# A change to a kernel

A Trainium2 kernel in raw Bass. Each change is traced through the code before it is run; then its result is given, and at the end why.

## The inputs

From the reference program:

~~~python
D_MODEL = 1024
BATCH = 1
SEQ = 512
DEPTH = 2
GRID_W = 64
CTX_LEN = 256
N_EVEN = (DEPTH + 1) // 2
N_ODD = DEPTH // 2
EPS = 1e-6
ROPE_THETA = 10000.0
CONV_K = 5
Q_BLOCK = 128
DN_HEADS = 8
DN_DK = 128
DN_DV = 128
DN_CHUNK = 64
SSD_HEADS = 16
SSD_HEAD_DIM = 64
SSD_GROUPS = 2
SSD_STATE = 128
SSD_CHUNK = 128
SSD_INNER = SSD_HEADS * SSD_HEAD_DIM
DA_HEADS = 8
DA_DIM = 64
MLA_HEADS = 8
MLA_Q_RANK = 512
MLA_KV_RANK = 256
MLA_NOPE = 128
MLA_ROPE = 64
MLA_V = 128
FFN_HIDDEN = ((8 * D_MODEL + 3 * 256 - 1) // (3 * 256)) * 256
DN_QK = DN_HEADS * DN_DK
DN_VW = DN_HEADS * DN_DV
SSD_BC = SSD_GROUPS * SSD_STATE
EV_CONV = 2 * DN_QK + DN_VW + SSD_INNER + 2 * SSD_BC
EV_GATE = DN_VW + SSD_INNER
EV_SMALL = 4 * DN_HEADS + 2 * SSD_HEADS
EV_IN = EV_CONV + EV_GATE + EV_SMALL
EV_CONV_SPLITS = [DN_QK, 2 * DN_QK, 2 * DN_QK + DN_VW, 2 * DN_QK + DN_VW + SSD_INNER, 2 * DN_QK + DN_VW + SSD_INNER + SSD_BC]
EV_MIX = DN_VW + SSD_INNER
DA_QK = DA_HEADS * 2 * DA_DIM
~~~

The reference program's inputs, by name, type and shape:

~~~text
x: float32 [1, 512, 1024]
c: float32 [1, 1024]
ctx: float32 [1, 256, 1024]
c_ctx: float32 [1024]
ada_w: float32 [2, 1024, 6144]
ada_b: float32 [2, 6144]
norm_mix: float32 [2, 1024]
norm_ffn: float32 [2, 1024]
ffn_w_in: float32 [2, 1024, 5632]
ffn_w_out: float32 [2, 2816, 1024]
ev_w_in: float32 [1, 1024, 6720]
ev_conv_w: float32 [1, 5, 4608]
ev_conv_b: float32 [1, 4608]
dn_a_log: float32 [1, 2, 8]
dn_dt_bias: float32 [1, 2, 8]
dn_norm: float32 [1, 128]
ssd_a_log: float32 [1, 2, 16]
ssd_dt_bias: float32 [1, 2, 16]
ssd_d: float32 [1, 16]
ssd_norm: float32 [1, 1024]
ev_w_out: float32 [1, 2048, 1024]
od_w_in: float32 [1, 1024, 3904]
da_q_norm: float32 [1, 64]
da_k_norm: float32 [1, 64]
da_lambda: float32 [1, 4, 64]
da_sub_norm: float32 [1, 128]
mla_q_a_norm: float32 [1, 512]
mla_w_uq: float32 [1, 512, 1536]
mla_kv_a_norm: float32 [1, 256]
mla_w_ukv: float32 [1, 256, 2048]
mla_q_norm: float32 [1, 192]
mla_k_norm: float32 [1, 192]
od_w_out: float32 [1, 2048, 1024]
~~~

## The kernel

This version passes the check below. Parts that the changes do not touch are left out, as marked.

~~~python
import math
from contextlib import ExitStack
import numpy as np
import concourse.bass as bass
from concourse import mybir
P = 128
D = 1024
KD = D // P
LAT = 512
CTX = 256
T = LAT + CTX
NT = T // P
# ... lines 13 to 96 left out
    table, slab, use, chunk = {}, 0, 0, 0
# ... lines 98 to 121 left out
SQUARED0 = {r: sum(len(SQUARED[x]) for x in range(1, r)) for r in (1, 2, 3)}
ADDED = {r: [(k, parts) for k, parts in SQUARED[r] if 0 < k < KD - 1] for r in (1, 2, 3)}
ADDED0 = {r: sum(len(ADDED[x]) for x in range(1, r)) for r in (1, 2, 3)}
SPLIT0 = {r: sum(KD - WHOLE[x] for x in range(1, r)) for r in (1, 2, 3)}
NORM_OF = {1: (0, 3, V_NFFN), 2: (1, 0, V_NMIX + 8), 3: (1, 3, V_NFFN + 8)}
SHARED = {"dn_oq": ("graw_in", 16), "out_done": ("x_in0", 16), "kr_in": ("x_in2", 16), "un_hi": ("rstd_ln", 1), "un_lo": ("rstd_done", 1), "uh0": ("sd_in0", 48), "uh1": ("sd_in1", 48), "dn_z": ("gate_exp", 4), "dn_w": ("edges", 6),
# ... lines 128 to 137 left out
          "at_x": ("un_rot", 21), "at_m": ("un_add", 21), "at_s": ("un_ss", 37), "at_r": ("un_rec", 37),
# ... lines 139 to 175 left out
def slabs(a):
    S = schedule()
    out = np.zeros((sum(n for name, (_, n, _, _) in S.items()), P, 2048), np.float32)
# ... lines 179 to 190 left out
    for layer in range(2):
        fi, fo = by_row(a["ffn_w_in"][layer]).reshape(P, KD, 2, HIDDEN), by_row(a["ffn_w_out"][layer])
        for g, n in enumerate(GROUPS):
            c0 = sum(GROUPS[:g])
# ... lines 195 to 211 left out
def ada_blocks(w):
# ... lines 213 to 217 left out
    rows = np.asarray(w).transpose(0, 2, 1).reshape(48, 2, P, D).transpose(0, 2, 1, 3)
    out = out.reshape(48, P, 2048)
    out[ADA_FIRST:] = rows[ADA_FIRST:].reshape(48 - ADA_FIRST, P, 2048)
    return out
def build(nc, a, out, scr):
# ... lines 223 to 228 left out
    def sig(name):
        name = SHARED[name][0] if name in SHARED else name
        if name not in table:
            table[name] = whole.enter_context(nc.semaphore(name))
        return table[name]
# ... lines 234 to 237 left out
    with whole:
# ... lines 239 to 256 left out
        ps = whole.enter_context(nc.psum_tensor("ps", [P, 8, 512], f32))
# ... lines 258 to 307 left out
            nsq = [tile(st, f"nsq{j}", [T]) for j in range(2)]
            nrs = tile(st, "nrs", [T])
            nmd = [tile(st, f"nmd{j}", [LAT]) for j in range(4)]
            nsl = tile(st, "nsl", [T])
        with ExitStack() as st:
            H1h, H1l = tile(st, "H1h", [KD, LAT], f32r), tile(st, "H1l", [KD, LAT], f32r)
        with ExitStack() as st:
            att = tile(st, "att", [16, LAT])
            Ah, Al = tile(st, "Ah", [16, LAT], f32r), tile(st, "Al", [16, LAT], f32r)
            asq = [tile(st, f"asq{j}", [LAT]) for j in range(2)]
            ars = [tile(st, f"ars{j}", [LAT]) for j in range(2)]
        gemm.close()
        with ExitStack() as st:
            TTs = tile(st, "TTs", [NT, 2, 4, P])
            vtok, ktok = tile(st, "vtok", [NT, 512]), tile(st, "ktok", [NT, 512])
            ATs = tile(st, "ATs", [NT, 2, 4, P])
            dv = tile(st, "dv", [4, T])
            Sall = tile(st, "Sall", [2, 4, P])
            Sst = [Sall[:, d, :, :] for d in range(2)]
            with ExitStack() as s2:
                rr = [tile(s2, f"rr{d}", [4, P]) for d in range(2)]
                vn = [tile(s2, f"vn{d}", [4, P]) for d in range(2)]
                vs = [tile(s2, f"vs{d}", [4, P]) for d in range(2)]
                to = [tile(s2, f"to{d}", [4, P]) for d in range(2)]
            KE = tile(st, "KE", [NT, 4, P])
            KEsys = tile(st, "KEsys", [BS, BS])
            bpad, bsys = tile(st, "bpad", [2, BS]), tile(st, "bsys", [2, BS])
            bsc = tile(st, "bsc", [2, BS])
            ksm, krc, kcol, qcol = (tile(st, n, [BS]) for n in ("ksm", "krc", "kcol", "qcol"))
            osum, orst = tile(st, "osum", [NT, 4]), tile(st, "orst", [NT, 4])
            dq, dk = (tile(st, f"d{n}", [4, T]) for n in "qk")
            dgg = {j: tile(st, f"dgg{j}", [2, NT, 4]) for j in (0, 2, 3, 4)}
            with ExitStack() as s3:
                rhs = [tile(s3, f"rhs{j}", [4, P]) for j in range(8)]
            with ExitStack() as s3:
                Vall = tile(s3, "Vall", [2, BS, BS])
                Wall, WT0c = tile(s3, "Wall", [BS, BS]), tile(s3, "WT0c", [BS, BS])
            with ExitStack() as s3:
                X5 = [tile(s3, f"X5{j}", [4, BS]) for j in range(NT)]
                X6 = [tile(s3, f"X6{j}", [4, 64]) for j in range(2)]
            with ExitStack() as s3:
                zbuf = tile(s3, "zbuf", [4, T])
                xjunk = tile(s3, "xjunk", [2, 4, P])
            KEc = Sall[:, :, :, :].rearrange("p d h n -> p (d h n)").rearrange("p (i s) -> p i s", s=BS)
            Bs = [banks(2 * d, 2, BS * BS).rearrange("p (i n) -> p i n", i=BS) for d in range(2)]
            Wc, WTc = (Wall[:, :, :], KEc), (WT0c[:, :, :], KEsys[:, :, :])
            dsq = TTs[:, 0:3, :, :, :].rearrange("p c d h n -> p (c d h n)").rearrange("p (h t) -> p h t", h=4)
            dout = ktok[:, :, :].rearrange("p c n -> p (c n)").rearrange("p (h t) -> p h t", h=4)
            oacc = dv[:, :, :].rearrange("p h t -> p (h t)").rearrange("p (c h n) -> p c h n", c=NT, h=4)
            R6 = dv[:, :, :].rearrange("p h t -> p (h t)")[:, 0:24 * 64].rearrange("p (s n) -> p s n", n=64)
        def place(name, kb, shape, dt=f32):
            with ExitStack() as st:
                if kb:
                    tile(st, f"{name}_at", [256 * kb])
                return tile(st, name, shape, dt)
        xtok, Btok = place("xtok", 48, [2, NT, 512]), place("Btok", 8, [2, NT, P])
        GM = [place(f"GM{j}", 80 + 4 * j, [8, P]) for j in range(3)]
        sz, szl = ([place(f"{n}{g}", 104 + 12 * g, [4, T], dt) for g in range(2)] for n, dt in (("sz", f32), ("szl", f32r)))
        srhs = [place(f"srhs{j}", 16 * (j // 4) + 2 * (j % 4), [4, P]) for j in range(8)]
        hst = [[place(f"hst{g}{d}", 36 + 4 * g + 2 * d, [512]) for d in range(2)] for g in range(2)]
        sxs = [[place(f"sxs{g}{d}", 24 + 4 * g + 2 * d, [512]) for d in range(2)] for g in range(2)]
        ssq = [place(f"ssq{j}", 140 + 2 * j, [4, P]) for j in range(2)]
        srsb = place("srs", 144, [2, P])
        srs = [srsb[:, j, :] for j in range(2)]
        ecs = [place(f"ecs{j}", 44 + 2 * j, [512]) for j in range(2)]
        cbd = place("cbd", 14, [P + NT * 32])
        cbf, dte = cbd[:, 0:P], cbd[:, P:P + NT * 32].rearrange("p (t n) -> p t n", t=NT)
        grows, heads_of = place("grows", 32, [T], f32r), place("heads_of", 72, [32 * 64], f32r)
        MhL, MhC = place("MhL", 32, [16, LAT], f32r), place("MhC", 80, [16, CTX], f32r)
        MlL, MlC = place("MlL", 64, [8, LAT], f32r), place("MlC", 96, [8, CTX], f32r)
        sx = [xT[:, 4 * g:4 * g + 4, :] for g in range(2)]
# ... lines 379 to 385 stand in the diff
        prb = [place(f"prb{j}", 120 + 6 * j, [2, T]) for j in range(3)]
        pT = [place(f"pT{j}", 109 + 2 * j, [4, P]) for j in range(4)]
        stats = place("stat", 146, [24])
        stat = [stats[:, 8 * j:8 * j + 8] for j in range(3)]
        def phase_begin(eng, k):
            for e in ("pe", "act", "dve", "pool"):
                eng.wait_ge(sig(f"{e}_phase"), k)
        def phase_end(eng, name, n=1):
            eng.drain().then_inc(sig(f"{name}_phase"), n)
        def loop(eng, n, body, first=0):
            if n - 1 > first:
                with eng.Fori(first, n - 1) as i:
                    body(i, False)
            body(n - 1, True)
        class Link:
            def __init__(self, eng, name, start=0):
                self.eng, self.sem, self.n = eng, sig(name), start
            def __call__(self, ins):
                self.n = self.n + 1
                ins.then_inc(self.sem, 1)
                self.eng.wait_ge(self.sem, self.n)
        def wide(t, k=KD, w=256):
            return t[:, 0:k * w].rearrange("p (k n) -> p k n", k=k)
        def load_slab(sp, n, i):
            w = width(n, i)
            sp.wait_ge(sig("slab_lo"), 2 * i + n + 1)
            for x in range(2):
                h = slice(x * w // 2, (x + 1) * w // 2)
                src = a["slabs"][n + 2 * i, :, h] if type(i) is int else \
                    a["slabs"][ds(2 * i + n, 1), :, h].rearrange("a p n -> p (a n)")
                sp.dma_start(raw[n % 2][:, h], src).then_inc(sig(f"slab_in{n % 2}"), 16)
        def width(n, i):
            n = n + 2 * i if type(i) is int else n
            if n == S["lat1"][0] + 3 or S["uq1"][0] <= n < S["ukv1"][0]:
                return 1024
            if S["ukv1"][0] <= n < S["out1"][0]:
                return 512
            return 256 * GROUPS[2] if any(S[f"fo{l}2"][0] <= n < S[f"fo{l}2"][0] + 4 for l in (0, 1)) else 2048
        def hi_slab(act, n, i, before=None):
            w = width(n, i)
            act.wait_ge(sig(f"slab_in{n % 2}"), 32 * i + 32 * (n // 2 + 1))
            if before is not None:
                act.wait_ge(sig("gemm_done"), before)
            nc.scalar.activation(Wh[n % 2][:, 0:w], raw[n % 2][:, 0:w], ACT.Copy).then_inc(sig("slab_hi"), 1)
        def lo_slab(pool, n, i):
            w = width(n, i)
            pool.wait_ge(sig("slab_hi"), 2 * i + n + 1)
            nc.gpsimd.tensor_tensor(Wl[n % 2][:, 0:w], raw[n % 2][:, 0:w], Wh[n % 2][:, 0:w].bitcast(f32),
                                    ALU.subtract).then_inc(sig("slab_lo"), 1)
        scr_p = scr["chunks"].rearrange("m p t -> p m t")
        vscr = scr["values"]
        mix_p = scr["mix"].rearrange("m p t -> p m t")
        def product(pe, pair, use, lhs, rhs, k, w, m=P, order=None, ready=None, cols=None, done="gemm_done", span=None):
            if use is not None:
                pe.wait_ge(sig(f"gemm_evac{pair}"), use + 1)
            for s, c in enumerate(order or range(k)):
                if span and not span[0] <= s < span[1]:
                    continue
                if ready:
                    ready(s)
                for b, at, t0, t1 in cols or ((0, 0, 0, min(w, 512)), (1, 0, 512, w)):
                    if t1 <= t0:
                        continue
                    o = ps[0:m, 2 * pair + b, at:at + t1 - t0]
                    nc.tensor.matmul(o, lhs(c)[0], rhs(c, t0, t1)[0], start=(s == 0), stop=False)
                    nc.tensor.matmul(o, lhs(c)[0], rhs(c, t0, t1)[1], start=False, stop=False)
                    last = nc.tensor.matmul(o, lhs(c)[1], rhs(c, t0, t1)[0], start=False, stop=(s == k - 1))
            return last.then_inc(sig(done), 1) if done else last
        def normed_low(eng, r, x, k):
            eng.wait_ge(sig("nq_ld"), 16 * (r - 1) + 8 * x + k + 1)
        def slab_ready(pe, n, i):
            pe.wait_ge(sig("slab_lo"), 2 * i + n + 3)
        def pe_wide(pe, name, k, hh, hl, w, ready=None, r=None):
# ... lines 459 to 537 left out
        def pe_fo_split(pe):
            n0, ns, u0, c0 = S["fo02"]
            first, n = sum(GROUPS[:2]), GROUPS[2]
# ... lines 541 to 584 left out
        def pe_ada_rows(pe, j, b, arrived):
            pe.wait_ge(sig(f"ada_in{j}"), arrived)
            pe.wait_ge(sig("ada_taken"), b + 1)
            for half in range(2):
                for x in range(4):
                    k = 4 * half + x
                    ins = nc.tensor.matmul(ps[32 * x:32 * x + 32, 4 + j, 0:256], csil[:, k, :], wide(ada[j])[:, k, :],
                                           start=(half == 0), stop=(half == 1), tile_position=(0, 32 * x))
# ... lines 593 to 668 left out
        def block32(x):
            return slice(BS * x, BS * x + BS)
        def pe_deltanet(pe, g):
            for q, c in enumerate(INTRA):
                tc = slice(c * P, (c + 1) * P)
# ... lines 674 to 689 left out
            for q, c in enumerate(INTRA):
                tc = slice(c * P, (c + 1) * P)
# ... lines 692 to 730 left out
            def far(q, c):
# ... lines 732 to 734 left out
                for h in range(4):
                    for d in range(2):
                        near, away = slice(64 * d, 64 * d + 64), slice(64 - 64 * d, 128 - 64 * d)
# ... lines 738 to 740 left out
            def corner(q, c):
# ... lines 742 to 745 left out
                for h in range(4):
                    for d in range(2):
                        near, away = slice(64 * d, 64 * d + 64), slice(64 - 64 * d, 128 - 64 * d)
# ... lines 749 to 776 left out
            for k in range(NT):
                cs = [ORDER[d][k] for d in range(2)]
                if k:
                    for bank, src, name in ((0, dk, "rec_ks"), (2, dq, "rec_qs")):
                        for d in range(2):
                            tc = slice(cs[d] * P, (cs[d] + 1) * P)
                            pe.wait_ge(sig("rec_s"), 10 * g + 2 * (k - 1) + d + 1)
                            if k > 1 and bank == 2:
                                pe.wait_ge(sig("rec_t"), 10 * g + 2 * (k - 2) + d + 1)
                            for h in range(4):
                                ins = nc.tensor.matmul(ps[:, bank + d, h * P:(h + 1) * P], src[:, h, tc], Sst[d][:, h, :],
# ... lines 788 to 847 left out
        def pe_ssd(pe):
            def turned(n):
                g, c = SITEMS[n]
                tc = slice(c * P, (c + 1) * P)
# ... lines 852 to 855 left out
                done = sum(len(x) for slot, x in SFIN.items() if slot + 1 < n - 2)
# ... lines 857 to 877 left out
            def within(n):
# ... lines 879 to 883 left out
                for h in range(8):
                    half = slice(64 * (h % 2), 64 * (h % 2) + 64)
                    ins = nc.tensor.matmul(ps[half, 4, (h // 2) * P:(h // 2 + 1) * P], xtok[:, g, c, h * 64:(h + 1) * 64],
                                           GM[n % 3][:, h, :], start=True, stop=True, tile_position=(0, 64 * (h % 2)))
                ins.then_inc(sig("sd_y"), 1)
            def read(slot, d):
# ... lines 890 to 893 left out
                tc = slice(c * P, (c + 1) * P)
                n = READS.index((g, k, d))
                pe.wait_ge(sig("ss_s"), past("ss_s") + UPDATES.index((g, k - 1, d)) + 1)
                if n:
                    name, count = read_free(slot, d)
                    pe.wait_ge(sig(name), count)
# ... lines 900 to 902 left out
            def spread(slot, d):
# ... lines 904 to 907 left out
                tc = slice(c * P, (c + 1) * P)
# ... lines 909 to 974 left out
        for first, n, w, span, gain, r in ((0, 8, LAT, 64, V_DAQ, 0), (8, 8, T, 64, V_DAK, 1), (36, 1, T, 64, V_MKR, 3),
                                           (16, 8, LAT, P, V_MQN, None), (24, 4, LAT, 64, V_MQR, 2), (28, 8, T, P, V_MKN, None)):
            for m in range(n):
                UNITS.append((first + m, w, span, gain, r, sum(x[4] is not None for x in UNITS)))
        QKV = []
        for name in ("qk1", "lat1", "dv1", "uq1", "ukv1"):
            for i in range(S[name][1]):
                for cc in range(1 if (name, i) == ("lat1", 3) else 2):
                    up = name == "ukv1"
                    m = i // 2 * 2 + cc if up else 2 * i + cc
                    kind = "rows" if name == "dv1" or up and i % 2 else "latent" if name == "lat1" and m < 6 else "unit"
                    QKV.append((name, S[name][0] + i, cc, kind, m if kind != "unit" else sum(x[3] == "unit" for x in QKV),
                                S[name][2] + i, S[name][3] + 2 * i + cc))
        SQUARES = [x for x in QKV if x[3] != "rows"]
        STORED = [x for x in QKV if x[3] != "latent"]
        ROOTS = [x for x in QKV if x[3] == "unit" or x[3] == "latent" and x[4] in (3, 5)]
        def chunk_width(x):
            return UNITS[x[4]][1] if x[3] == "unit" else T if x[3] == "rows" or x[4] >= 4 else LAT
        def latent(t, k):
            at = LAT * min(k, 4) + T * max(k - 4, 0)
            return t[:, at:at + (LAT if k < 4 else T)]
        def summed_by(eng, z):
            x = SQUARES[z]
            eng.wait_ge(sig("un_ss" if x[3] == "unit" else "la_ss"), x[4] + 1)
        def rooted_by(eng, z):
            x = ROOTS[z]
            eng.wait_ge(sig("un_root" if x[3] == "unit" else "la_root"), x[4] + 1 if x[3] == "unit" else x[4] // 2)
        def pe_chunk(pe, x):
            name, n, cc, kind, m, use, chunk = x
            k, cols = {"uq1": 4, "ukv1": 2}.get(name, KD), P if (kind, m) == ("unit", 16) else 256
            lw, ll = wide(Wh[n % 2], k, cols), wide(Wl[n % 2], k, cols)
            def tokens(c, t0, t1):
                if k == KD:
                    return Hh[:, c, t0:t1], Hl[:, c, t0:t1]
                c = c if k == 4 else c + 4
                return latent(Lh, c)[:, t0:t1], latent(Ll, c)[:, t0:t1]
            if cc == 0:
                slab_ready(pe, n, 0)
            def arrived(s):
                normed_low(pe, 2, 0, s)
                if s == 4:
                    pe_part_sum(pe, 2, 1)
            if (kind, m) == ("unit", 8):
                normed_low(pe, 2, 1, KD - 1)
            if kind != "rows":
                product(pe, cc, use, lambda c: (lw[:, c, cc * P:(cc + 1) * P], ll[:, c, cc * P:(cc + 1) * P]), tokens, k, chunk_width(x),
                        ready=arrived if chunk == S["qk1"][3] else None)
                return
            pe.wait_ge(sig(f"gemm_evac{cc}"), use + 1)
            for r in range(3):
                t = (3 * cc + r) * P
                o = ps[:, 2 * cc + r // 2, (r % 2) * 256:(r % 2) * 256 + 256]
                for c in range(k):
                    h, l = tokens(c, t, t + P)
                    nc.tensor.matmul(o, h, lw[:, c, :], start=(c == 0), stop=False)
                    nc.tensor.matmul(o, h, ll[:, c, :], start=False, stop=False)
                    ins = nc.tensor.matmul(o, l, lw[:, c, :], start=False, stop=(c == k - 1))
            ins.then_inc(sig("gemm_done"), 1)
        def pe_sums(pe, x):
            name, n, cc, kind, m, use, chunk = x
            if kind == "rows":
                return
            w, e, z = chunk_width(x), STORED.index(x) if kind == "unit" else 0, SQUARES.index(x)
            span = UNITS[m][2] if kind == "unit" else P
            pe.wait_ge(sig(f"gemm_evac{cc}"), use + 2)
            first, last = (True, True) if kind == "unit" else (m in (0, 4), m in (3, 5))
            if first:
                z = sum(ROOTS.index(y) < len(ROOTS) and QKV.index(y) < QKV.index(x) for y in ROOTS)
                if z:
                    rooted_by(pe, z - 1)
            z = SQUARES.index(x)
            for b, (t0, t1) in enumerate(((0, 512), (512, w))):
                if t1 > t0:
                    ins = nc.tensor.matmul(ps[:, 6 + b, 0:t1 - t0], ones if span == P else blk, usq[z % 2][:, t0:t1], start=first, stop=last)
            ins.then_inc(sig("un_ss" if kind == "unit" else "la_ss"), 1)
        def pe_qkv1(pe):
            pe.wait_ge(sig("ada_taken"), ADA_ROWED + 64)
            for q, x in enumerate(QKV):
                name, n, cc = x[0:3]
                if name == "uq1" and x[4] == 17:
                    pe.wait_ge(sig("la_lo"), 6)
                    pe.wait_ge(sig("la_hi"), 6)
                pe_chunk(pe, x)
# ... lines 1058 to 1063 stand in the diff
                ITEMS.append((kind, hh, x))
        def groups_of(n):
            if ITEMS[n % 12][0] == "da":
                return [[(0, kt) for kt in range(3 * j, 3 * j + 3)] for j in range(2)]
            return [[(b, kt) for kt in (2 * j, 2 * j + 1) for b in range(2)] for j in range(3)]
        def group_first(n):
            return 28 * (n // 12) + sum(len(groups_of(m)) for m in range(n % 12))
        def pe_attention(pe):
# ... lines 1072 to 1092 stand in the diff
                ins.then_inc(sig("at_s"), 1)
            def turned(i, n, j):
                g = group_first(n) + j
                if j == 0:
                    pe.wait_ge(sig("at_p"), past("at_p") + 12 * i + n + 1)
                pe.wait_ge(sig("at_pt"), past("at_pt") + 28 * i + g + 1)
                for s_, (b, kt) in enumerate(groups_of(n)[j]):
                    ins = nc.tensor.transpose(ps[:, 6, s_ * P:(s_ + 1) * P], prb[n % 3][:, b, kt * P:(kt + 1) * P], ident)
                ins.then_inc(sig("at_tr"), 1)
            def output(i, n, j):
                g, groups = group_first(n) + j, groups_of(n)
                kind, hh, x = ITEMS[n % 12]
                if j == 0:
                    pe.wait_ge(sig("at_o"), past("at_o") + 12 * i + n + 1)
                pe.wait_ge(sig("at_pt"), past("at_pt") + 28 * i + g + 2)
                v_, w = (av, P) if kind == "da" else (mv, 2 * P)
                if j == 0 and x == 0:
                    pe.wait_ge(sig(f"at_in{hh}{int(kind == 'ml')}"), 16 * (i + n // 12 + 1))
                for y in range(3 if kind == "da" else 2):
                    kt = groups[j][y][1] if kind == "da" else groups[j][2 * y][1]
                    ins = nc.tensor.matmul(ps[:, 7, 0:w], v_[hh][:, kt * P:(kt + 1) * P],
                                           pT[g % 4][:, y * w // P:(y + 1) * w // P, :], start=(kt == 0), stop=(kt == NT - 1))
                if j == len(groups) - 1:
                    ins.then_inc(sig("at_pv"), 1)
            def turn(i, first, last):
                for n in range(12):
                    if not (last and n == 11):
                        scores(i, n + 1)
                    if first and n == 0:
                        continue
                    m = n - 1 if n else 11
                    k = i if n else i - 1
                    for j in range(len(groups_of(m))):
                        turned(k, m, j)
                        if j:
                            output(k, m, j - 1)
                        elif not (first and n == 1):
                            before = (m - 1) % 12
                            output(k if m else k - 1, before, len(groups_of(before)) - 1)
            for cc in range(2):
                pe.wait_ge(sig(f"gemm_evac{cc}"), S["out1"][2] + 1)
            pe.wait_ge(sig("un_sin"), 21)
            scores(0, 0)
            turn(0, True, False)
            with pe.Fori(1, 3) as i:
                turn(i, False, False)
            turn(3, False, True)
            for j in range(3):
                turned(3, 11, j)
                if j:
                    output(3, 11, j - 1)
                else:
                    output(3, 10, len(groups_of(10)) - 1)
            output(3, 11, 2)
        def pe_ffn(pe, layer, w):
            hh, hl = (H1h, H1l) if layer else (Hh, Hl)
            for grp, n in enumerate(GROUPS):
                pe_wide(pe, f"fi{layer}{grp}", KD, hh, hl, w, r=None if grp else 2 * layer + 1)
                first = 22 * layer + sum(GROUPS[:grp])
                if (layer, grp) == (0, 2):
                    pe_fo_split(pe)
                else:
                    pe_wide(pe, f"fo{layer}{grp}", n, Gh, Gl, w, ready=lambda s: pe.wait_ge(sig("hid_lo"), first + s + 1))
        def att_arrived(pe, s):
            for k in {0: (0,), 1: (1,), 2: (2,), 4: (3,), 6: (4,), 8: (5,), 10: (6,), 12: (7,)}.get(s, ()):
                pe.wait_ge(sig("an_sq"), past("an_sq") + k + 1)
                if k >= 2:
                    pe.wait_ge(sig("an_root"), past("an_root") + k - 1)
                nc.tensor.matmul(ps[:, 4 + k % 2, :], ones, asq[k % 2][:, :], start=True, stop=True).then_inc(sig("an_ss"), 1)
            pe.wait_ge(sig("an_lo"), past("an_lo") + s + 1)
        def tensor_program(pe):
# ... lines 1164 to 1202 left out
        def act_high(act, r, w, layer, part, k):
            act.wait_ge(sig("mod_done"), 8 * r + k + 1)
            c = 48 * layer + 8 * part + k
# ... lines 1206 to 1230 left out
        def act_part_high(act, r, x, k):
            layer, part, _ = NORM_OF[r]
            hh, (t0, t1) = H1h if r == 3 else Hh, HALVES[r][x]
            act.wait_ge(sig("nq_md"), 16 * (r - 1) + 8 * x + k + 1)
            src, bias = nmd[k % 4][:, 0:t1 - t0], mod[:, int(t0 >= LAT), 48 * layer + 8 * part + k:48 * layer + 8 * part + k + 1]
# ... lines 1236 to 1355 left out
        def act_deltanet(act, g):
# ... lines 1357 to 1414 left out
            def corner_taken(q, c):
                act.wait_ge(sig("dn_y6"), 6 * g + q + 1)
                for d in range(2):
                    near, away = slice(64 * d, 64 * d + 64), slice(64 - 64 * d, 128 - 64 * d)
# ... lines 1419 to 1606 left out
        def act_late(act, name, i, jj):
            if name not in LATE:
                return
            u, per, half, _ = late_chunk(name, i, jj)
            act.wait_ge(sig("late_c"), past("late_c") + 2)
            for c in range(per):
                j = c if per == 2 else jj
                act.wait_ge(sig("ada_taken"), late_taken(name, u + c - 1))
                act.dma_start(adl[:, j, :].unsqueeze(1), a["ada"].rearrange("b p n -> p b n")[:, ds(ADA_IN0 + half, 1), j * D:(j + 1) * D])\
# ... lines 1616 to 1641 left out
        def act_attention(act):
            def exps(i, n):
                kind, hh, x = ITEMS[n % 12]
# ... lines 1645 to 1647 left out
                for x in range(2):
                    ins = nc.scalar.activation(prb[n % 3][:, x, :], banks(b0, 3, 2 * T)[:, x * T:(x + 1) * T], ACT.Exp,
                                               bias=st[:, x:x + 1], scale=(64 if kind == "da" else 192) ** -0.5,
# ... lines 1651 to 1657 left out
            def taken(i, n):
                kind, hh, x = ITEMS[n % 12]
                act.wait_ge(sig("at_pv"), past("at_pv") + 12 * i + n + 4)
                w, c = (P, x * P) if kind == "da" else (2 * P, 2 * x * P)
                nc.scalar.activation(att[:, ds(2 * i + (hh if kind == "da" else 8 + hh), 1), c:c + w], ps[:, 7:8, 0:w], ACT.Copy)\
# ... lines 1663 to 1748 left out
        def rows_stored(e):
            return sum(x[3] == "rows" for x in STORED[e % 4:e + 1:4])
# ... lines 1751 to 1753 left out
        def act_qkv1(act):
            def taken(x):
# ... lines 1756 to 1760 left out
                else:
# ... lines 1762 to 1764 left out
                    if kind == "rows":
# ... lines 1766 to 2032 left out
        def dve_low(dve, r, w, layer, part, k):
            dve.wait_ge(sig("hi_done"), 8 * r + k + 1)
            c = 48 * layer + 8 * part + k
# ... lines 2036 to 2040 left out
        def dve_gains(dve, r):
            layer, part, gain = NORM_OF[r]
            c, n = 48 * layer + 8 * part, 1 if r == 3 else 2
# ... lines 2044 to 2046 left out
        def dve_part_steps(dve, r, x):
            layer, part, _ = NORM_OF[r]
            hh, hl = (H1h, H1l) if r == 3 else (Hh, Hl)
            (t0, t1), c = HALVES[r][x], 48 * layer + 8 * part
# ... lines 2051 to 2077 left out
        def dve_ada(dve, u, half, j, x):
            if x == 0:
                dve.wait_ge(sig(f"ada_in{j}"), 8 * ADA_FIRST + 16 * half + 16)
# ... lines 2081 to 2088 left out
        def dve_late(dve, name, i, jj):
            if name not in LATE:
                return
            u, per, half, call = late_chunk(name, i, jj)
# ... lines 2093 to 2095 left out
            for c in range(per):
                j = c if per == 2 else jj
                dve.wait_ge(sig(f"ada_in{j}"), 8 * ADA_FIRST + 16 * (ADA_IN0 - ADA_FIRST) + 16 * half + 16)
# ... lines 2099 to 2104 left out
            at = slice(0, 2) if per == 2 else slice(jj, jj + 1)
# ... lines 2106 to 2184 left out
        def dve_deltanet(dve, g):
# ... lines 2186 to 2217 left out
            for j in range(BS - 1):
                n = BS - 1 - j
                spans = ((slice(j + 1, BS), slice(j, j + 1), slice(0, j + 1)), (slice(0, n), slice(n, n + 1), slice(n, BS)))
                held = [ps[:, 5, 256 * d:256 * d + n * (j + 1)].rearrange("p (i n) -> p i n", n=j + 1) for d in range(2)]
                for d, (rows, pivot, cols) in enumerate(spans):
                    if j:
                        dve.wait_ge(sig("dn_sv"), sv + 4 * j + 7 + d)
                    nc.vector.tensor_tensor(held[d], Bs[d][:, rows, pivot].broadcast_to([P, n, j + 1]),
                                            V[d][:, pivot, cols].broadcast_to([P, n, j + 1]), ALU.mult).then_inc(sig("dn_sv"), 1)
                for d, (rows, pivot, cols) in enumerate(spans):
                    dve.wait_ge(sig("dn_sv"), sv + 4 * j + 9 + d)
                    nc.vector.tensor_tensor(V[d][:, rows, cols], V[d][:, rows, cols], held[d], ALU.subtract).then_inc(sig("dn_sv"), 1)
# ... lines 2230 to 2252 left out
            def bank(b):
                return ps[:, b, :].rearrange("p (h n) -> p h n", h=4)
            def gated(f):
                c = FINAL[f][0]
                dve.wait_ge(sig("dn_ot"), 6 * g + f + 1)
                nc.vector.scalar_tensor_tensor(dout[:, :, c * P:(c + 1) * P], bank(6 + f % 2), vec[:, V_DNN:V_DNN + 1],
# ... lines 2259 to 2261 left out
            for k in range(NT):
                cs = [ORDER[d][k] for d in range(2)]
                for d in range(2):
                    c = cs[d]
                    if k:
                        dve.wait_ge(sig("rec_ks"), 10 * g + 2 * (k - 1) + d + 1)
                        nc.vector.tensor_tensor(bank(d), bank(d), bc(2, d, c), ALU.mult).then_inc(sig("rec_m"), 1)
                        dve.wait_ge(sig("rec_m"), 10 * g + 2 * (k - 1) + d + 1)
                        nc.vector.tensor_tensor(rr[d][:, :, :], vtok[:, c, :].rearrange("p (h n) -> p h n", h=4), bank(d),
                                                ALU.subtract).then_inc(sig("rec_r"), 1)
                for d in range(2):
                    if k < NT - 1:
                        dve.wait_ge(sig("rec_su"), 10 * g + 2 * k + d + 1)
                        if k:
                            dve.wait_ge(sig("rec_sd"), 8 * g + 2 * (k - 1) + d + 1)
                            nc.vector.tensor_tensor(Sst[d], Sst[d], bank(6 + d), ALU.add).then_inc(sig("rec_s"), 1)
                        else:
                            nc.vector.tensor_copy(Sst[d], bank(6 + d)).then_inc(sig("rec_s"), 1)
# ... lines 2280 to 2283 left out
                for d in range(2):
                    c = cs[d]
                    dve.wait_ge(sig("rec_ob"), 12 * g + 2 * k + d + 1)
                    if k:
                        dve.wait_ge(sig("rec_t"), 10 * g + 2 * (k - 1) + d + 1)
                        if c in seen:
                            nc.vector.tensor_tensor(bank(4 + d), bank(4 + d), to[d][:, :, :], ALU.add).then_inc(sig("rec_acc"), 1)
                            dve.wait_ge(sig("rec_acc"), 6 * g + len(seen_twice) + 1)
                            seen_twice.add(c)
                            nc.vector.tensor_tensor(oacc[:, c, :, :], oacc[:, c, :, :], bank(4 + d), ALU.add).then_inc(sig("rec_o"), 1)
                        else:
                            nc.vector.tensor_tensor(oacc[:, c, :, :], to[d][:, :, :], bank(4 + d), ALU.add).then_inc(sig("rec_o"), 1)
                    else:
                        nc.vector.tensor_copy(oacc[:, c, :, :], bank(4 + d)).then_inc(sig("rec_o"), 1)
# ... lines 2298 to 2318 left out
        def dve_ssd(dve):
# ... lines 2320 to 2339 left out
            def joined(g, c, bank, name, n):
                y = ps[:, bank, :].rearrange("p (h n) -> p h n", h=4)
# ... lines 2342 to 2379 left out
            def finished(x):
                n, (g, c) = FINS.index(x), x
                tc = slice(c * P, (c + 1) * P)
# ... lines 2383 to 2390 left out
            def mixed_low(c):
# ... lines 2392 to 2394 left out
                else:
                    g = c // 4 - 2
                    dve.wait_ge(sig("ss_out"), past("ss_out") + max(n + 1 for n, x in enumerate(FINS) if x[0] == g))
                    lat, ctx, ll, lc = (t[g][:, c % 4, w] for t in (sz, szl) for w in (slice(0, LAT), slice(LAT, T)))
# ... lines 2399 to 2440 left out
        def residual(dve, use, pair, layer, part, k, w):
            dve.wait_ge(sig("gemm_done"), use)
            c = 48 * layer + 8 * part
# ... lines 2444 to 2448 left out
        def residual_half(dve, r, x, k, pair, layer, part, done):
            t0, t1 = HALVES[r][x]
            c = 48 * layer + 8 * part + k
# ... lines 2452 to 2503 left out
        def dve_ffn(dve, layer, w):
            for grp, n in enumerate(GROUPS):
                first = 22 * layer + sum(GROUPS[:grp])
# ... lines 2507 to 2616 left out
        def dve_attention(dve):
            def maxima(i, n):
                kind, hh, x = ITEMS[n % 12]
                st, b0 = stat[n % 3], 3 * (n % 2)
                dve.wait_ge(sig("at_s"), past("at_s") + 12 * i + n + 1)
# ... lines 2622 to 2624 left out
                nc.vector.tensor_scalar(st[:, 0:2], st[:, 0:2], -(64 if kind == "da" else 192) ** -0.5, None, ALU.mult)\
                    .then_inc(sig("at_m"), 1)
            def weights(i, n):
                kind, hh, x = ITEMS[n % 12]
# ... lines 2629 to 2633 left out
                if kind == "da":
# ... lines 2635 to 2639 left out
                done = sum(ITEMS[m % 12][0] == "da" for m in range(n % 12)) + 8 * (n // 12) + 1
# ... lines 2641 to 2712 left out
        def sp_stage(sp, name, start=0):
# ... lines 2714 to 2734 left out
        def sync_program(sp):
# ... lines 2736 to 2767 left out
            for g in range(2):
# ... lines 2769 to 2778 left out
                for t, m in ((sB[g], 32 + g), (sC[g], 34 + g)):
                    sp.dma_start(t, scr["chunks"][m]).then_inc(sig(f"sd_in{g}"), 16)
# ... lines 2781 to 2805 left out
            for n in range(n0, S["out1"][0] + 1):
                early = "rows" if n >= S["ukv1"][0] + 6 else None
                for x in STORED:
                    if (x[1], x[3]) == (n - 1, early):
                        store_chunk(sp, x)
                if n < S["out1"][0]:
                    load_slab(sp, n + 2, 0)
                for x in STORED:
                    if x[1] == n - 1 and x[3] != early:
                        store_chunk(sp, x)
                if n == S["uq1"][0] + 1:
                    sp.wait_ge(sig("gemm_done"), S["uq1"][3])
                    stored(sp, unit_store(8))
                    heads_da_keys(sp, 0, 0)
                if n == S["uq1"][0] + 2:
                    stored(sp, unit_store(0))
                    heads_da_queries(sp, 0, 0)
                if n == S["ukv1"][0] + 1:
                    sp.wait_ge(sig("gemm_done"), S["ukv1"][3])
                    for e in (unit_store(16), unit_store(25)):
                        stored(sp, e)
                    rope_keys(sp)
                if n == S["ukv1"][0] + 2:
                    stored(sp, unit_store(17))
                    heads_ml_rope(sp, 0, 0)
                    heads_ml_queries(sp, 0, 0)
                if n == S["ukv1"][0] + 3:
                    stored(sp, unit_store(29))
                    heads_ml_keys(sp, 0, 0)
                    for x in STORED:
                        if x[1] == S["dv1"][0]:
                            stored(sp, STORED.index(x))
                    head_values(sp, 0, 0, 0)
                if n == S["ukv1"][0] + 4:
                    for x in STORED:
                        if x[1] == S["ukv1"][0] + 1:
                            stored(sp, STORED.index(x))
                    head_values(sp, 0, 0, 1)
            phase_begin(sp, 12)
            for j in range(4):
                sp.wait_ge(sig(f"ustore{j}"), 16 * sum(x[3] == "rows" for x in STORED[j::4]))
            for j in range(2):
                sp.wait_ge(sig(f"uh{j}"), past(f"uh{j}") + 32 * len(range(j, len(UNITS), 2)))
            heads_da_keys(sp, 0, 1)
            heads_da_queries(sp, 0, 1)
            heads_ml_rope(sp, 0, 1)
            heads_ml_queries(sp, 0, 1)
            heads_ml_keys(sp, 0, 1)
            for x in range(2):
                head_values(sp, 0, 1, x)
            for i in range(1, 4):
                for hh in range(2):
                    sp.wait_ge(sig("at_s"), past("at_s") + 12 * i + 6 * hh - 7)
                    heads_da_keys(sp, i, hh)
                    heads_da_queries(sp, i, hh)
                    sp.wait_ge(sig("at_s"), past("at_s") + 12 * i + 6 * hh - 6)
                    heads_ml_rope(sp, i, hh)
                    heads_ml_queries(sp, i, hh)
                    heads_ml_keys(sp, i, hh)
                    sp.wait_ge(sig("at_pv"), past("at_pv") + 12 * i + 6 * hh - 3)
                    for x in range(2):
                        head_values(sp, i, hh, x)
            sp_stage(sp, "out1", 1)
            sp_ffn(sp, 1)
            u0 = S[f"fo1{len(GROUPS) - 1}"][2]
            for k in range(KD):
                sp.wait_ge(sig(f"gemm_evac{k % 2}"), u0 + k // 2 + 2)
                sp.dma_start(out[k], xT[:, k, 0:LAT]).then_inc(sig("out_done"), 16)
            sp.wait_ge(sig("out_done"), past("out_done") + 16 * KD)
        def unit_store(m):
            return [STORED.index(x) for x in STORED if x[3:5] == ("unit", m)][0]
        def stored(sp, e):
            m = STORED[e][4]
            if STORED[e][3] == "unit":
                sp.wait_ge(sig(f"uh{m % 2}"), past(f"uh{m % 2}") + 32 * (m // 2 + 1))
# ... lines 2881 to 2894 stand in the diff
                    sp.dma_start((krh, krl)[part][64 * half:64 * half + 64, :].bitcast(f32), scr[name][36, 0:64, :]).then_inc(sig("kr_in"), 16)
        def heads_ml_rope(sp, i, hh):
            for half, name in enumerate(("chunks", "lows")):
                sp.dma_start(mrs[hh][64 * half:64 * half + 64, :].bitcast(f32), scr[name][24 + i, 64 * hh:64 * hh + 64, 0:LAT])\
                    .then_inc(sig(f"ml_in{hh}"), 16)
        def heads_ml_queries(sp, i, hh):
            for part, name in enumerate(("chunks", "lows")):
                sp.dma_start((mqh, mql)[part][hh][:, :].bitcast(f32), scr[name][2 * i + hh + 16, :, 0:LAT]).then_inc(sig(f"ml_in{hh}"), 16)
        def heads_ml_keys(sp, i, hh):
            for part, name in enumerate(("chunks", "lows")):
                sp.dma_start((mkh, mkl)[part][hh][:, :].bitcast(f32), scr[name][2 * i + hh + 28, :, :]).then_inc(sig(f"ml_in{hh}"), 16)
        def head_values(sp, i, hh, x):
            sp.dma_start((av, mv)[x][hh][:, :].rearrange("p (t n) -> p t n", n=P),
                         vscr[x].rearrange("(t p) n -> p t n", p=P)[:, :, ds(256 * i + P * hh, P)]).then_inc(sig(f"at_in{hh}{x}"), 16)
        def store_chunk(sp, x):
            name, n, cc, kind, m, use, chunk = x
            e = STORED.index(x)
            if kind == "rows":
                sp.wait_ge(sig(f"gemm_evac{cc}"), use + 2)
                src = ebuf[e % 4][:, :].rearrange("p (t n) -> p t n", t=3)
                dst = vscr[int(name == "ukv1")].rearrange("(t p) n -> p t n", p=P)[:, 3 * cc:3 * cc + 3, 256 * (m // 2):256 * (m // 2) + 256]
            else:
                first, w = UNITS[m][0:2]
                for name, t, dst in (("un_hi", uh, "chunks"), ("un_lo", ul, "lows")):
                    sp.wait_ge(sig(name), past(name) + m + 1)
                    sp.dma_start(scr[dst][first, :, 0:w], t[m % 2][:, 0:w].bitcast(f32)).then_inc(sig(f"uh{m % 2}"), 16)
                return
            sp.dma_start(dst, src).then_inc(sig(f"ustore{e % 4}"), 16)
        block = whole.enter_context(nc.Block())
        @block.sync
        def _(sp):
            sync_program(sp)
        @block.scalar
        def _(act):
            scalar_program(act)
        @block.gpsimd
        def _(pool):
            gpsimd_program(pool)
        @block.vector
        def _(dve):
            vector_program(dve)
        @block.tensor
        def _(pe):
            tensor_program(pe)
def kernel(**inputs):
    import concourse.bacc as bacc
    from concourse.bass_utils import run_bass_kernel_spmd
    f32 = mybir.dt.float32
    host = {name: np.asarray(v) for name, v in inputs.items()}
    nc = bacc.Bacc("TRN2", target_bir_lowering=False, num_devices=1)
    weights, gate_w = slabs(host)
    tokens = np.concatenate([host["x"][0], host["ctx"][0]], axis=0)
    packed = {"slabs": weights, "gate_w": gate_w, "ada": ada_blocks(host["ada_w"]), "small": small_vectors(host),
              "xT": np.ascontiguousarray(tokens.T).reshape(KD, P, T), "consts": constants(),
              "cond": np.broadcast_to(np.stack([host["c"][0], host["c_ctx"]]), (P, 2, D))}
    arrays, a = {}, {}
    for name, arr in packed.items():
        arrays["in_" + name] = np.ascontiguousarray(arr, np.float32)
        a[name] = nc.dram_tensor("in_" + name, arr.shape, f32, kind="ExternalInput").ap()
    out = nc.dram_tensor("out", (KD, P, LAT), f32, kind="ExternalOutput").ap()
    kw = {}
    scr = {"chunks": nc.dram_tensor("chunks", (52, P, T), f32, **kw).ap(),
           "values": nc.dram_tensor("values", (2, T, D), f32, **kw).ap(),
           "lows": nc.dram_tensor("lows", (37, P, T), f32, **kw).ap(),
           "mix": nc.dram_tensor("mix", (16, P, T), f32, **kw).ap()}
    build(nc, a, out, scr)
    r = run_bass_kernel_spmd(nc, [arrays], core_ids=[0])
    return np.ascontiguousarray(r.results[0]["out"].reshape(D, LAT).T).reshape(1, LAT, D)
~~~

## The check

Each version is built for the chip and then run in the instruction-level simulator with its race detector on. The run must end, and the outputs must be finite and agree with the reference within bounds. A version can fail by a data race, a semaphore race, a deadlock, NaN or inf, wrong values, a read of memory that it has not written, or a refusal by the build. The simulator fills memory that was never written with NaN and refuses most reads of bytes that still belong to an earlier tile.

## Change 1, to the kernel above

~~~diff
--- before.py
+++ after.py
@@ -379,7 +379,7 @@
         sflat = raws[:, :, :].rearrange("p a n -> p (a n)")
         sB, sC = ([sflat[:, 2048 * x + g * T:2048 * x + (g + 1) * T] for g in range(2)] for x in range(2))
         das, dak, mkh, mkl, mqh, mql, mrs = ([place(f"{n}{j}", at + (b0, b1)[j], shape, f32r) for j in range(2)] for n, at, b0, b1, shape in (
-            ("das", 0, 64, 81, [2, 2, LAT]), ("dak", 8, 64, 81, [2, T]), ("mkh", 0, 2, 95, [T]), ("mkl", 3, 2, 95, [T]),
+            ("das", 0, 64, 81, [2, LAT]), ("dak", 8, 64, 81, [2, T]), ("mkh", 0, 2, 95, [T]), ("mkl", 3, 2, 95, [T]),
             ("mqh", 0, 10, 101, [LAT]), ("mql", 2, 10, 101, [LAT]), ("mrs", 4, 10, 101, [LAT])))
         krh, krl = place("krh", 26, [T], f32r), place("krl", 29, [T], f32r)
         av, mv = [place("av0", 18, [T]), place("av1", 138, [T])], [place("mv0", 21, [T]), place("mv1", 78, [T])]
@@ -1058,6 +1058,7 @@
                 if q:
                     pe_sums(pe, QKV[q - 1])
             pe_sums(pe, QKV[-1])
+        BESIDE = ((0, 0), (1, 0), (0, 1), (1, 1), (0, 2), (3, 0), (1, 2), (3, 1), (2, 0), (2, 1), (3, 2), (2, 2))
         ITEMS = []
         for hh in range(2):
             for kind, x in (("da", 0), ("da", 1), ("ml", 0), ("da", 2), ("da", 3), ("ml", 1)):
@@ -1072,21 +1073,32 @@
             def scores(i, n):
                 kind, hh, x = ITEMS[n % 12]
                 if x == 0:
-                    name, count = (f"da_in{hh}", 96) if kind == "da" else (f"ml_in{hh}", 96)
+                    name, count = (f"da_in{hh}", 64) if kind == "da" else (f"ml_in{hh}", 96)
                     pe.wait_ge(sig(name), past(name) + count * (i + n // 12) + count)
                     if kind == "ml":
                         pe.wait_ge(sig("kr_in"), past("kr_in") + 64)
                 pe.wait_ge(sig("at_e"), past("at_e") + 12 * i + n + 1)
                 b0 = 3 * (n % 2)
                 four = ((1, 0, 256, b0 + 1, 256), (0, 0, 512, b0, 0), (0, 512, T, b0 + 1, 0), (1, 256, T, b0 + 2, 0))
+                if kind == "da":
+                    tq = slice(x * P, (x + 1) * P)
+                    shared = 8 * i + sum(ITEMS[m % 12][0] == "da" for m in range(n))
+                    for z, y in BESIDE:
+                        b, t0, t1, bank, c = four[z]
+                        if (z, y) == (2, 0):
+                            pe.wait_ge(sig("at_beside"), shared + 1)
+                        rows, q, k = slice(64 * b, 64 * b + 64), int(y == 2), int(y == 1)
+                        ins = nc.tensor.matmul(ps[:, bank, c:c + t1 - t0], das[hh][rows, q, tq], dak[hh][rows, k, t0:t1],
+                                               start=(y == 0 and z != 2), stop=(y == 2), skip_group_check=True)
+                        if (z, y) == (0, 2):
+                            ins.then_inc(sig("at_beside"), 1)
+                    ins.then_inc(sig("at_s"), 1)
+                    return
                 for b, t0, t1, bank, c in four:
-                    tq = slice(x * P, (x + 1) * P) if kind == "da" else slice((2 * x + b) * P, (2 * x + b + 1) * P)
-                    if kind == "da":
-                        terms = ((das[hh][:, 0, b, tq], dak[hh][:, b, t0:t1]), (das[hh][:, 1, b, tq], dak[hh][:, b, t0:t1]))
-                    else:
-                        qh, ql, qr, kh, kl = (t[hh] for t in (mqh, mql, mrs, mkh, mkl))
-                        terms = ((qh[:, tq], kh[:, t0:t1]), (qh[:, tq], kl[:, t0:t1]), (ql[:, tq], kh[:, t0:t1]),
-                                 (qr[:, tq], krh[:, t0:t1]), (qr[:, tq], krl[:, t0:t1]))
+                    tq = slice((2 * x + b) * P, (2 * x + b + 1) * P)
+                    qh, ql, qr, kh, kl = (t[hh] for t in (mqh, mql, mrs, mkh, mkl))
+                    terms = ((qh[:, tq], kh[:, t0:t1]), (qh[:, tq], kl[:, t0:t1]), (ql[:, tq], kh[:, t0:t1]),
+                             (qr[:, tq], krh[:, t0:t1]), (qr[:, tq], krl[:, t0:t1]))
                     for y, (q, k) in enumerate(terms):
                         ins = nc.tensor.matmul(ps[:, bank, c:c + t1 - t0], q, k, start=(y == 0 and (b, t0) != (0, 512)),
                                                stop=(y == len(terms) - 1), skip_group_check=True)
@@ -2881,14 +2893,11 @@
             else:
                 sp.wait_ge(sig(f"ustore{e % 4}"), 16 * rows_stored(e))
         def heads_da_keys(sp, i, hh):
-            for half, name in enumerate(("chunks", "lows")):
-                sp.dma_start(dak[hh][64 * half:64 * half + 64, :, :].bitcast(f32),
-                             scr[name][2 * i + hh + 8, :, :].rearrange("(b p) t -> p b t", b=2)).then_inc(sig(f"da_in{hh}"), 16)
+            for part, name in enumerate(("chunks", "lows")):
+                sp.dma_start(dak[hh][:, part, :].bitcast(f32), scr[name][2 * i + hh + 8, :, :]).then_inc(sig(f"da_in{hh}"), 16)
         def heads_da_queries(sp, i, hh):
             for part, name in enumerate(("chunks", "lows")):
-                for half in range(2):
-                    sp.dma_start(das[hh][64 * half:64 * half + 64, part, :, :].bitcast(f32),
-                                 scr[name][2 * i + hh, :, 0:LAT].rearrange("(b p) t -> p b t", b=2)).then_inc(sig(f"da_in{hh}"), 16)
+                sp.dma_start(das[hh][:, part, :].bitcast(f32), scr[name][2 * i + hh, :, 0:LAT]).then_inc(sig(f"da_in{hh}"), 16)
         def rope_keys(sp):
             for part, name in enumerate(("chunks", "lows")):
                 for half in range(2):
~~~

### Trace

1. The hunks.
- Hunk 1: `das` shrinks from [2, 2, LAT] to [2, LAT], offsets unchanged.
- Hunk 2: adds the table `BESIDE`, 12 pairs (z, y).
- Hunk 3: the `da_in{hh}` count goes from 96 to 64; "da" scores become 12 matmuls with K=64 on partitions 0:64 or 64:128 into banks b0, b0+1, b0+2; new semaphore `at_beside`; an early `return`; the "ml" path is kept.
- Hunk 4: `heads_da_keys` and `heads_da_queries` load all 128 partitions, one DMA per part.

2. Space. `das` at 64 and 81 KiB now spans 4 KiB instead of 8; `dak` stays at 72 and 89 KiB, 6 KiB each. No new overlap arises.

3. DMA shapes and count. `dak[hh][:, part, :]` is [128, 768] from `scr[name][2*i+hh+8, :, :]`, [128, 768]. `das[hh][:, part, :]` is [128, 512] from `[2*i+hh, :, 0:LAT]`. The same DRAM chunks are read as before, behind the same `stored` waits. Per (i, hh): 2 + 2 DMAs = 64; before, 2 + 4 = 96. The wait `count * (i + n // 12) + count` gives 64 at i=0, 128 at i=1 (or i=0, n=12), 256 at the last. Could the next head's DMAs fill the count? For i=1, hh=0 SP waits `at_s >= 12 - 7 = 5`, the scores of items 0..4, which hold the four "da" items 0, 1, 3, 4 of hh=0. So loads of round i start only after the readers of round i-1 finished. Does any `SHARED` entry carry a `da_in` total as its base? The printed entries do not name `da_in`; the rest is left out. All bytes read, `rows`, q in {0,1}, k in {0,1}, are written by these four DMAs.

4. The arithmetic. Before: partitions held hi keys over lo keys, queries duplicated, giving qh·kh + qh·kl + ql·kh + ql·kl. Now sub-head b lies on partitions 64b:64b+64 of both tiles. y=0: q=0, k=0; y=1: q=0, k=1; y=2: q=1, k=0. That is hh + hl + lh, the three-term form of `product`. Only ql·kl is dropped, a product of two residuals, negligible. Every z in 0..3 has y=0, 1, 2 once, in rising order in `BESIDE`.

5. Banks and start flags. z=0: b=1, keys 0:256, bank b0+1, columns 256:512. z=1: b=0, 0:512, bank b0. z=2: b=0, 512:768, bank b0+1, columns 0:256. z=3: b=1, 256:768, bank b0+2. This is the same layout the exps read. Bank b0+1 holds two groups. (0,0) has `start`, clearing the bits of the whole bank on all four quadrants (M=128). (2,0) has `start=(y == 0 and z != 2)` false, finds clear bits in columns 0:256 and overwrites; (2,1), (2,2) add. The Trainium skill, "PSUM — Partial Sum Buffer", names this idiom as working when columns are disjoint. Banks b0 and b0+2 each get one `start` at (1,0) and (3,0).

6. Two row tiles in one bank. z=0 uses rows 64:128 and z=2 rows 0:64, both into b0+1; the same PSUM page says different row tiles must not reach one bank together. The closing lines: `ins.then_inc(sig("at_beside"), 1)` on (0,2), the last z=0 write, and `pe.wait_ge(sig("at_beside"), shared + 1)` before (2,0). Between them (3,0), (1,2), (3,1) go to b0+2 and b0. Are (0,0), (0,1) covered? The Trainium skill, "TensorE: Matmul & The Clock Gate", states matmuls complete in program order, so (0,2) finishing covers them. Other concurrent pairs: rows 0:64 into b0 beside rows 64:128 into b0+1 or b0+2, and rows 0:64 into b0+1 beside rows 64:128 into b0+2 after the wait, all separate banks.

7. The `at_beside` counts. "da" items per 12: n = 0,1,3,4,6,7,9,10, eight. Call order: `scores(0,0)`: shared 0, wait 1, one increment made. `scores(0,1)`: shared 1, wait 2. `scores(0,3)`: shared 2, wait 3. `scores(0,12)`: sum over range(12) = 8, wait 9, the ninth "da" call. `scores(1,1)`: 8 + 1, wait 10. Last: `scores(3,10)`: 24 + 7, wait 32, the thirty-second increment. Each wait equals the count including its own increment, issued earlier on the same engine: no deadlock, and no later increment is issued before the wait passes. Within `Fori`, `8 * i + const` has the form of the other register waits. The wait omits `past`, which is right for a fresh semaphore; `at_beside` is not in the printed `SHARED` lines.

8. A new semaphore. `sig` allocates on first use. The presence of `SHARED` suggests a tight budget; the number in use cannot be formed from the printed lines, so a refusal stays possible, not shown.

9. Operand legality. Both operands start at the same partition, 0 or 64, a permitted row tile position; output starts at PSUM partition 0, N ≤ 512 fp32. No `tile_position` is passed; whether the builder derives it is not printed. On float32r with K=64 at row 64 the Trainium skill does not say.

10. Across calls and readers. Consecutive calls alternate b0 = 0, 3, so item n+1's rows 64:128 into bank b0'+1 do not meet item n's tail. Item n+2 reuses the banks after `at_e >= 12i + n + 3`, an unchanged wait, which follows exps that depend on `at_s`. `at_s` is incremented once, on (2,2), the last matmul, as before; (3,2) and (1,2) on earlier issue finish before it by the order in step 6. The `return` skips only the "ml" loop and the trailing `at_s` increment, so the count stays at one per item. The transposes into bank 6 and outputs into bank 7 touch no score bank.

11. Weighing. DMA totals, `at_beside` counts, start flags and the three terms all agree. The riskiest new access is (2,0) writing bank b0+1 from rows 0:64 after z=0 wrote it from rows 64:128; `pe.wait_ge(sig("at_beside"), shared + 1)` closes it. Remaining doubts are the semaphore budget and the half-array float32r matmul, neither shown to fail. The forecast is a pass.

Verdict before the run: it passes the check (chance of passing: 77 in 100).

### Result

The version passed the check. It also gave the right result on a Trainium2 chip.

## Why change 1 passed

A near version failed with a data race:

~~~text
PsumBankConflict: PSUM bank conflict (core 0): PE WRITE(ps) and the earlier PE WRITE(ps) both use PSUM bank 1, partitions 0-31, and nothing orders them: the earlier instruction is PE instruction #10309 and engine PE is only synchronized with PE instructions through #10304. PSUM collision: two Tensor Engine matmuls from different row tiles (stationary operands at SBUF partitions 64 and 0, tiling mode 64x128) write the same PSUM bank quadrant (partitions 0-127 and 0-127) without ordering. The PE array runs different row tiles of one tiling mode concurrently; on trn2 this is NRT error 1004 (PSUM_COLLISION) at 4 or more fp32 columns per matmul and silently wrong sums at 1-2 columns.
[cut]
~~~

From that version to this one:

~~~diff
--- before.py
+++ after.py
@@ -1083,9 +1083,14 @@
                 if kind == "da":
                     tq = slice(x * P, (x + 1) * P)
+                    shared = 8 * i + sum(ITEMS[m % 12][0] == "da" for m in range(n))
                     for z, y in BESIDE:
                         b, t0, t1, bank, c = four[z]
+                        if (z, y) == (2, 0):
+                            pe.wait_ge(sig("at_beside"), shared + 1)
                         rows, q, k = slice(64 * b, 64 * b + 64), int(y == 2), int(y == 1)
                         ins = nc.tensor.matmul(ps[:, bank, c:c + t1 - t0], das[hh][rows, q, tq], dak[hh][rows, k, t0:t1],
                                                start=(y == 0 and z != 2), stop=(y == 2), skip_group_check=True)
+                        if (z, y) == (0, 2):
+                            ins.then_inc(sig("at_beside"), 1)
                     ins.then_inc(sig("at_s"), 1)
                     return
~~~

The weak place is bank b0+1, shared by two row tiles. In `four`, z=0 (b=1, columns 256:512) takes operands from partitions 64:128, and z=2 (b=0, columns 0:256) from partitions 0:64. The deciding rule is in the Trainium skill, "PSUM — Partial Sum Buffer": different row tiles may not access one PSUM bank at the same time, and software must order them. The message states the same rule.

`ins.then_inc(sig("at_beside"), 1)` on (0,2), the last z=0 write, and `pe.wait_ge(sig("at_beside"), shared + 1)` before (2,0) keep it. `shared` counts the earlier "da" calls, so the waits run from 1 at `scores(0, 0)` to 32 at `scores(3, 10)`, each met only by that call's own increment.

The near version lacks these lines and fails on bank 1, which is b0+1 with b0 = 0, with stationary operands "at SBUF partitions 64 and 0". The pair is likely (0,2) and (2,0). Queue order and three intervening matmuls did not count as ordering.

In the kernel before the change the same bank was shared, but every "da" matmul spanned all 128 partitions, so no two row tiles existed. `start=(y == 0 and z != 2)` keeps (2,0) from clearing the written-bits a second time. The chip run gave the right result.

The trace in hindsight. Step 6 decided it, naming the row-tile pair in bank b0+1 and the `at_beside` increment and wait; step 7's counts (1, 2, 3, 9, 10, 32) hold. Step 3 rested on left-out `SHARED` lines, step 8 on an unformed semaphore total, step 9 on unprinted builder behaviour, step 10 on the left-out wait of the exps. The result settles these doubts: the build accepted the new semaphore and the K=64 float32r matmuls without `tile_position`, the `da_in` counts met, and dropping the low-by-low product stayed within bounds, also on the chip.

To carry over. When a change splits 128-partition matmuls into row tiles (operands at partitions 0 and 64), list the PSUM bank and quadrants each tile writes; where two row tiles of one tiling mode share a bank quadrant, find an increment on the first tile's last write or a later matmul and a wait before the second tile's first, its value recounted per call, or an explicit drain between them.
